# A change to a kernel

A Trainium2 kernel in Tile. Each change is traced through the code before it is run; then its result is given, and at the end why.

## The inputs

From the reference program:

~~~python
D_MODEL = 1024
BATCH = 1
SEQ = 512
DEPTH = 2
N_A_LAYERS = DEPTH // 2
N_B_LAYERS = DEPTH - N_A_LAYERS
LRU_WIDTH = D_MODEL * 3 // 2
LRU_BLOCKS = 16
LRU_BLOCK_W = LRU_WIDTH // LRU_BLOCKS
CONV_WIDTH = 4
LRU_C = 8.0
N_Q_HEADS = 16
N_KV_HEADS = 2
GROUP = N_Q_HEADS // N_KV_HEADS
HEAD_DIM = 64
ATT_WIDTH = N_Q_HEADS * HEAD_DIM
WINDOW = 128
BLOCK = 128
EPS = 1e-6
DEPTH_2 = 1
H_NSA = 4
H_DIL = 6
H_SB = 6
DIL_PAIRS = ((128, 1), (512, 4), (2048, 16))
N_DIL_GROUPS = len(DIL_PAIRS)
H_PER_DIL = H_DIL // N_DIL_GROUPS
CMP_LEN = 32
CMP_STRIDE = 16
CMP_HIDDEN = 128
SEL_BLOCK = 64
SEL_TOPK = 16
WIN_NSA = 512
Q_BLOCK = 128
D_FF = 4 * D_MODEL
N_SOFTMAX_HEADS = H_NSA + H_DIL
RMS_EPS = 1e-6
NEG_INF = -1e30
FORCE_BONUS = 1e4
NSA_Q_W = H_NSA * HEAD_DIM
NSA_KV_W = 6 * HEAD_DIM
NSA_GATE_W = 3 * H_NSA
DIL_W = 3 * H_DIL * HEAD_DIM
SB_W = 3 * H_SB * HEAD_DIM
D_PROJ = NSA_Q_W + NSA_KV_W + NSA_GATE_W + DIL_W + SB_W
D_CAT = (H_NSA + H_PER_DIL + H_SB) * HEAD_DIM
def setup_inputs(seed=0):
    out = dict(first_inputs(seed))
    for name, value in second_inputs(seed + 1).items():
        if name != "x":
            out[name + "_2"] = value
    return out
def setup_inputs(seed=0):
    import zlib
    import numpy as np
    out = dict(_drawn_inputs(seed))
    spreads = {}
    factors = {'a_norm_g': 4.885,
     'a_gate_r_b': 8.0,
     'a_gate_i_b': 8.0,
     'kv_norm_g': 8.0,
     'k_norm_g': 8.0,
     'b_norm_g': 8.0,
     'q_norm_g': 8.0,
     'sinks': 27.627,
     'norm_mix_2': 18.774,
     'norm_mlp_2': 27.88,
     'qk_gain_nsa_2': 40.587,
     'qk_gain_dil_2': 53.004,
     'cmp_pe_2': 24.816}
    for name, (base, spread) in spreads.items():
        noise = np.random.default_rng([zlib.crc32(name.encode()), seed]).standard_normal(out[name].shape)
        drawn = base * np.exp(spread * noise) if base else spread * noise
        out[name] = jnp.asarray(drawn.astype(out[name].dtype))
    for name, factor in factors.items():
        out[name] = (out[name] * factor).astype(out[name].dtype)
    return out
~~~

## The kernel

This version passes the check below. Parts that the changes do not touch are left out, as marked.

~~~python
from contextlib import ExitStack
from itertools import cycle
import numpy as np
import concourse.bass as bass
import concourse.tile as tile
from concourse import mybir
F32 = mybir.dt.float32
F32R = mybir.dt.float32r
I32 = mybir.dt.int32
AF = mybir.ActivationFunctionType
OP = mybir.AluOpType
AX = mybir.AxisListType
P = 128
S = 512
D = 1024
KT = D // P
NB = S // P
# ... lines 18 to 22 left out
SL_DIL = SL_2[:6]
SL_NSA = SL_2[6:]
LN2_HI = 0.693359375
LN2_LO = -2.12194440e-4
ORDER = mybir.DependencyInfo(mybir.DependencyClass.NoSync, mybir.DependencyReason.DATA)
# ... lines 28 to 42 stand in the diff
        pool = lambda name, bufs: ctx.enter_context(tc.tile_pool(name=name, bufs=bufs))
        self.const = pool("const", 1)
        self.xp = pool("xres", 1)
        self.xh = pool("xhl", 2)
        self.wr = pool("wraw", 2)
        self.ws = pool("wsplit", WB)
# ... lines 49 to 54 stand in the diff
        self.tp = ph.enter_context(self.tc.tile_pool(name=name, bufs=1))
        self.roles(**roles)
        return ph
    def roles(self, **roles):
# ... lines 59 to 66 stand in the diff
        if name in ("cms", "cry", "crt"):
            return self.sm.tile([P, 8], F32, name=name, tag=name, bufs=1)[:, :n]
        if name[:2] in ("ms", "hr", "nr", "nv"):
            return self.sm.tile([P, 32], F32, name=name, tag="sd", bufs=6)[:, :n]
        w = 8 if n <= 8 else 32
        return self.sm.tile([P, w], F32, name=name, tag=f"s{w}", bufs=30 if w == 8 else 4)[:, :n]
    def tmp(self, shape, tag, bufs, dt=F32, name=None):
        return self.tp.tile(shape, dt, name=name or tag, tag=tag, bufs=bufs)
# ... lines 75 to 82 left out
    def split(self, hi, lo, src, pool=False):
        self.nc.scalar.activation(hi, src, AF.Copy)
        self.low(lo, src, hi, pool)
# ... lines 86 to 98 left out
    def wchunk(self, src, n, kper, per, gains=None):
        nc = self.nc
        raw = self.wr.tile([P, 1024], F32, name="raw", tag="raw")
        nc.sync.dma_start(raw[:, :kper * n], src)
        out = []
        for k0 in range(0, kper, per):
            ks = range(k0, min(k0 + per, kper))
            m = len(ks) * n
            hi = self.ws.tile([P, 512], F32R, name="whi", tag="whi")[:, :m]
            lo = self.ws.tile([P, 512], F32R, name="wlo", tag="wlo")[:, :m]
            src_ = raw[:, k0 * n:k0 * n + m]
            nc.scalar.activation(hi, src_, AF.Copy)
            self.low(lo, src_, hi, self.pool_low)
            out.append((ks, hi.rearrange("p (k n) -> p k n", n=n), lo.rearrange("p (k n) -> p k n", n=n)))
        return out
    def linear(self, src, kt, n, xs, token_major, banks, kper=2):
        nc = self.nc
        nb = NB if token_major else n // P
        for c in range(kt // kper):
            for ks, hi, lo in self.wchunk(src[c], n, kper, 2 if n <= 256 else 1):
                for b in range(nb):
                    if c == 0 and ks[0] == 0:
                        banks.append(self.ps("d"))
# ... lines 122 to 136 left out
    def linear2(self, src, xs, outs, cls=False):
        nc = self.nc
        banks = []
        for c in range(2):
            for ks, hi, lo in self.wchunk(src[c], 256, 4, 2):
                for b in range(NB):
                    if c == 0 and ks[0] == 0 and b % 2 == 0:
                        banks.append(self.ps("d"))
                    out = banks[b // 2][:, b % 2 * 256:b % 2 * 256 + 256]
                    t = slice(b, None, NB) if cls else slice(b * P, (b + 1) * P)
                    for j in range(2):
                        k = 4 * c + ks[j]
                        xhi, xlo = xs(k)
                        for i, (a_, b_) in enumerate(((xhi, hi), (xhi, lo), (xlo, hi))):
# ... lines 151 to 159 left out
    def run(self, *gens):
        for _ in self.mix(*gens):
            pass
    def mix(self, *gens):
        live = [list(g) + [0.0] if isinstance(g, tuple) else [g, 1.0, 0.0] for g in gens]
        while live:
            for item in list(live):
                item[2] += item[1]
                while item[2] >= 1.0 - 1e-9:
                    item[2] -= 1.0
                    try:
                        next(item[0])
                    except StopIteration:
                        live.remove(item)
                        break
            yield
    def setup(self):
        nc, d, const = self.nc, self.d, self.const
        t = lambda name, shape, dt=F32: const.tile(shape, dt, name=name)
        self.x = [self.xp.tile([P, S], F32, name=f"x{k}") for k in range(KT)]
# ... lines 180 to 191 left out
        ps = self.ps("d")
# ... lines 193 to 206 left out
                self.x2[k // 4] = self.xh.tile([P, 4, 2, S], F32R, name="xhl", tag="xhl")
# ... lines 208 to 218 left out
    def stats(self, bank, sq_tile, rows=True, cls=False):
        nc = self.nc
        acc = []
# ... lines 222 to 231 left out
        ps = self.ps(bank)
# ... lines 233 to 295 left out
    def layer_a(self):
        nc, d = self.nc, self.d
        self.pool_low = False
        with self.phase("a", d="012345", t="67"):
# ... lines 300 to 305 left out
            st = {}
            def branch(g):
# ... lines 308 to 315 left out
                xc, xh = [], []
                for j in range(3):
# ... lines 318 to 323 left out
                    for i in range(3):
                        o = 3 - i
                        nc.vector.scalar_tensor_tensor(c[:, o:], xn[:, :S - o], cw(i), c[:, o:], OP.mult, OP.add)
                    s = self.tmp([P, 2, S], "xcs", 6, F32R)
                    self.split(s[:, 0], s[:, 1], c, True)
                    xc.append(c)
                    xh.append(s)
                st[g] = [xc, xh]
            def gate(g):
                gt = []
                yield from self.linear(d["a_w_in"][2 * g + 1], KT, 384, self.xs, False, gt)
                out = []
                for j in range(3):
# ... lines 337 to 341 left out
                    out.append(gg)
                st[g].append(out)
            def recur(g):
                xc, xh, gates = st[g]
                pairs = [(0, 0), (1, 0), (0, 1), (1, 1), (2, 1), (1, 2), (2, 2)]
                w = [[(hi[:, i], lo[:, i]) for ks, hi, lo in self.wchunk(d["a_bd"][r, g], P, 7, 4) for i in range(len(ks))] for r in range(2)]
                b3 = lambda name: self.tmp([P, 3, S], name, 1)
                la, a3, v3 = b3("la"), b3("a3"), b3("v3")
                for j in range(3):
                    ch = 3 * g + j
                    for r in range(2):
                        ps = self.ps("d")
                        ks = [(i, k) for i, (k, jj) in enumerate(pairs) if jj == j]
                        for n_, (i, k) in enumerate(ks):
                            hi, lo = w[r][i]
                            nc.tensor.matmul(ps, lhsT=hi, rhs=xh[k][:, 0], start=n_ == 0, stop=False)
                            nc.tensor.matmul(ps, lhsT=hi, rhs=xh[k][:, 1], start=False, stop=False)
                            nc.tensor.matmul(ps, lhsT=lo, rhs=xh[k][:, 0], start=False, stop=n_ == len(ks) - 1)
# ... lines 360 to 371 left out
                if g == 3:
                    y.append(self.xh.tile([P, 4, 2, S], F32R, name="y3", tag="xhl"))
                for j in range(3):
# ... lines 375 to 378 left out
                    self.split(y[g][:, j, 0], y[g][:, j, 1], hs, g < 3)
            self.run(branch(0))
            self.run(gate(0))
            self.lam_const()
            for g in range(1, 4):
                self.run(branch(g))
                recur(g - 1)
                self.run(gate(g))
            recur(3)
            ys = lambda k: (y[k // 3][:, k % 3, 0], y[k // 3][:, k % 3, 1])
            self.roles(d="67012345")
            for m in range(2):
# ... lines 391 to 393 left out
                self.run(self.linear(d["a_w_out"][m], 12, 512, ys, False, out), (self.early(4 * m), 0.25))
                self.add_residual(out, 4 * m)
    def head_norm(self, raws, heads, fac=None, off=0):
# ... lines 397 to 404 left out
        wide_ = lambda c: c[:, off:off + NB].unsqueeze(2).to_broadcast([P, NB, heads])
# ... lines 406 to 410 left out
        if fac is not None:
            nc.vector.tensor_tensor(v3(y), v3(y), fac.unsqueeze(1).to_broadcast([P, NB, heads]), OP.mult)
        for t in range(NB):
            r = raws[t][:, :n].rearrange("p (h e) -> p h e", h=heads)
            nc.vector.tensor_tensor(r, r, y[:, t * heads:(t + 1) * heads].unsqueeze(2).to_broadcast([P, heads, 64]), OP.mult)
    def urgent(self):
        return self.tc.high_priority(HI)
    def take(self, banks, n):
        out = []
        with self.urgent():
            for t in range(NB):
                r = self.tmp([P, 256], "raw", self.raws) if n <= 256 else self.nat()
                self.evac(r[:, :n], banks[t][:, :n])
                out.append(r)
        return out
    def flip_in(self, src, n, role="t"):
        ps = self.ps(role)
# ... lines 428 to 430 left out
    def stack(self, src, heads, dst, ts):
        src = src.rearrange("p (h e) -> p h e", h=heads)
        for h0 in range(0, heads, 4):
            s = self.tmp([P, 4, 2, 64], self.stk, self.stks, F32R, "stk")
            self.split(s[:, :, 0], s[:, :, 1], src[:, h0:h0 + 4], True)
# ... lines 436 to 439 left out
    def double(self, src, heads, dst, ts):
        nc = self.nc
        s = self.tmp([P, heads, 2, 2, 64], self.stk, self.stks, F32R, "stk")
        v = src.unsqueeze(2).to_broadcast([P, heads, 2, 64])
        self.split(s[:, :, 0], s[:, :, 1], v)
        yield
        ps = self.flip_in(lambda i: s[:, i // 2, i % 2].rearrange("p u e -> p (u e)").bitcast(F32), 2 * heads)
# ... lines 447 to 450 left out
        nc.vector.tensor_tensor_reduce(p, sc, tab, slope, BIG, OP.add, OP.min, neg)
        nc.scalar.activation(p, p, AF.Exp, bias=neg, scale=-1.0, accum_out=den)
    def acc(self, group, out, lhsT, rhs, last=False):
        mm = self.nc.tensor.matmul(out, lhsT=lhsT, rhs=rhs, start=not group, stop=last)
        for m in group if last else group[:1]:
# ... lines 456 to 462 stand in the diff
        hi, lo = self.tmp([P, 512], "pt", 4, F32R, "pth"), self.tmp([P, 512], "pt", 4, F32R, "ptl")
        self.split(hi[:, :n], lo[:, :n], ps[:, :n])
        return hi, lo
    def vsplit(self, dst, src, heads, scale):
        v = src.rearrange("p (h e) -> p h e", h=heads)
        self.nc.scalar.activation(dst[:, :, 0:64], v, AF.Copy, scale=scale)
        self.nc.vector.scalar_tensor_tensor(dst[:, :, 64:128], v, scale, dst[:, :, 0:64].bitcast(F32), OP.mult, OP.subtract)
    def fold(self, out, o, n, j):
        if n == 512:
            for c in (0, 256):
                self.fold(out[:, c:c + 256], o[:, c:c + 256], 256, j)
            return
        a_, b_ = slice(64 * j, 64 * j + 64), slice(64 - 64 * j, 128 - 64 * j)
        t = self.tmp([P, 256], "fold", 2)
        tv = t if len(o.shape) == 2 else t.rearrange("p (a q) -> p a q", a=o.shape[1])
# ... lines 478 to 487 stand in the diff
    @staticmethod
    def idle(n):
        for _ in range(n):
            yield
    @staticmethod
    def seq(*gs):
        for g in gs:
            yield from g
    def layer_b(self):
        nc, d = self.nc, self.d
        self.pool_low, self.nats, self.pbs, self.stks, self.raws, self.pw, self.stk = True, 1, 5, 3, 8, 528, "stk"
        with self.phase("b", d="01", s="234", t="5", o="67"):
# ... lines 500 to 504 left out
            def consts():
                yield from self.idle(3)
# ... lines 507 to 509 left out
                yield from self.idle(6)
                nc.vector.tensor_scalar(nsink, self.rows[:, 512:528], -1.0, None, OP.mult)
                nc.vector.tensor_tensor(gqk, self.rows[:, 0:64], self.rows[:, 64:128], OP.mult)
                yield from self.idle(5)
                nc.vector.tensor_scalar(self.rb, self.rb, 0.5, None, OP.mult)
            vx = one("vx", [P, NB, 2, P], F32R)
            kt = one("kt", [P, 2, 2, S], F32R)
            big = lambda name: self.tmp([P, 4, 2, S], "big", 3, F32R, name)
            q, y, gate = {}, {}, {}
            ready, late = set(), {}
            def q_chunk(c, half):
                banks = []
                yield from self.linear2(d["b_w_q"][2 * c + half], self.xs, banks)
# ... lines 523 to 529 left out
                for t in range(NB):
                    yield from self.stack(raws[t], 4, q[c][:, 4 * half:4 * half + 4], slice(t * P, (t + 1) * P))
            def kv_chunk():
                banks = []
                x2, done = [big("xk0"), big("xk1")], {}
                def xk(k):
                    t = x2[k // 4]
                    if k not in done:
                        done[k] = t[:, k % 4, 0], t[:, k % 4, 1]
                        g = self.gains[:, 1, k:k + 1]
                        nc.scalar.activation(done[k][0], self.x[k], AF.Copy, scale=g)
                        nc.vector.scalar_tensor_tensor(done[k][1], self.x[k], g, done[k][0].bitcast(F32), OP.mult, OP.subtract)
                    return done[k]
                yield from self.linear2(d["w_kv"], xk, banks)
# ... lines 544 to 546 left out
                done.clear()
# ... lines 548 to 552 left out
                for t in range(NB):
                    r = raws[t][:, :P].rearrange("p (h e) -> p h e", h=2)
                    nc.vector.tensor_tensor(r, r, gqk.unsqueeze(1).to_broadcast([P, 2, 64]), OP.mult)
                    yield from self.double(r, 2, kt, slice(t * P, (t + 1) * P))
            def g_chunk(c, half):
                banks = []
                yield from self.linear(d["b_w_g"][2 * c + half], KT, 256, self.xs, False, banks, kper=4)
                for j in range(2):
                    hp = 2 * half + j
                    g = gate[c, hp] = self.tmp([P, S], "gate", 4)
# ... lines 563 to 567 left out
                    if (c, hp) in late:
                        late.pop((c, hp))()
                    yield
            def attend(c):
                y[c] = big("y")
                units = []
                for hp in range(4):
                    ctx = {}
                    for b in range(NB):
                        units.append(unit(c, hp, b, ctx))
                yield from self.pipeline(units)
            def unit(c, hp, b, ctx):
                nk = 2 if b else 1
                n = nk * P
                u = {}
                def s1():
                    sc = self.ps("s")
                    p = u["p"] = self.ptile().rearrange("p (j n) -> p j n", j=2)
# ... lines 586 to 588 left out
                    for j in range(2):
                        h = 2 * hp + j
                        out = sc[:, j * 256:j * 256 + n]
                        for i in range(2):
                            nc.tensor.matmul(out, lhsT=q[c][:, h, b * P:(b + 1) * P],
                                             rhs=kt[:, c, i, (b + 1 - nk) * P:(b + 1) * P], start=i == 0, stop=i == 1)
# ... lines 595 to 602 left out
                def s1b():
                    p, den = u["p"], u["den"]
                    nc.vector.reciprocal(den, den)
                    if c == 1 and (hp, b) >= POOL_FROM:
                        nc.gpsimd.tensor_tensor(p[:, :, :n], p[:, :, :n], den.unsqueeze(2).to_broadcast([P, 2, n]), OP.mult)
# ... lines 608 to 610 left out
                def s2():
                    u["pt"] = self.turned2([u["p"][:, j, i * P:(i + 1) * P] for i in range(nk) for j in range(2)])
                def s3():
# ... lines 614 to 617 left out
                    for i in range(nk):
                        for e in range(2):
                            nc.tensor.matmul(out, lhsT=vx[:, b + 1 - nk + i, c], rhs=u["pt"][e][:, i * 256:(i + 1) * 256],
                                             start=i == 0 and e == 0, stop=i == nk - 1 and e == 1)
# ... lines 622 to 639 left out
            ys = lambda k: (y[k // 4][:, k % 4, 0], y[k // 4][:, k % 4, 1])
# ... lines 641 to 658 left out
        self.roles(d=order)
# ... lines 660 to 662 left out
    def head(gen, n):
        for _ in range(n):
            try:
                next(gen)
            except StopIteration:
                return
            yield
    def mixers(self):
        nc, d = self.nc, self.d
        self.pool_low, self.nats, self.pbs, self.stks, self.raws, self.pw, self.stk = True, 3, PB, 3, RW, 512, "nat"
        with self.phase("c", d="01", s="234", t="5", o="67"):
# ... lines 674 to 687 left out
            vc = t("vc", [P, P])
            tk, vst, cat = {}, {}, {}
# ... lines 690 to 781 left out
            def dil_chunk(g, name, gains, fac, off):
# ... lines 783 to 790 left out
                for b in range(NB):
                    if gains:
                        v = raws[b][:, 256 - 64 * gains:].rearrange("p (h e) -> p h e", e=64)
                        nc.vector.tensor_tensor(v, v, gk[:, 3].unsqueeze(1).to_broadcast([P, gains, 64]), OP.mult)
                    ps = self.flip_in(lambda i: raws[b][:, i * P:(i + 1) * P], 2)
                    ts = slice(b * P, (b + 1) * P)
                    self.split(dst[:, :, 0, ts], dst[:, :, 1, ts], ps[:, :256].rearrange("p (i t) -> p i t", i=2))
                    yield
            def scores(out, q, k, rows, qs, ks):
                for i, (a_, b_) in enumerate(((0, 0), (0, 1), (1, 0))):
                    nc.tensor.matmul(out, lhsT=q[rows, a_, qs], rhs=k[rows, b_, ks], start=i == 0, stop=i == 2)
            def stick(p):
                ctx = {}
                return [stick_unit(p, j, bp, ctx) for j in range(2) for bp in range(2)]
            def stick_unit(pr, j, bp, ctx):
                rows = slice(64 * j, 64 * j + 64)
                u = {"p": [], "pt": []}
                def s1(k):
                    def f():
# ... lines 810 to 812 left out
                        qk = tk["s", pr]
                        scores(sc[:, :n], qk[:, 0], qk[:, 1], rows, slice(b * P, n), slice(0, n))
                        beta, fail = self.ptile(), self.ptile()
# ... lines 816 to 821 left out
                        u["p"].append(beta)
                    return f
                def s2():
                    blk = lambda k, i: u["p"][k][:, i * P:(i + 1) * P]
                    for i0 in range(0, 2 * bp + 2, 2):
                        ii = [i for i in (i0, i0 + 1) if i <= 2 * bp + 1]
                        u["pt"].append(self.turned2([blk(k, i) for i in ii for k in range(2) if k or i <= 2 * bp]))
                def s3():
                    if bp == 0:
                        ctx["o", j], ctx["g", j] = self.ps("o"), []
                    o, group = ctx["o", j], ctx["g", j]
                    c0 = 256 * bp
                    for i in range(2 * bp + 2):
# ... lines 835 to 837 left out
                        for e in range(2):
                            self.acc(group, out, vst[pr][:, i, j], pt[e][:, at:at + w], bp == 1 and i == 3 and e == 1)
                    if bp == 1:
                        if j == 0:
                            ctx["y"] = self.tmp([P, S], "y", YB)
                        self.fold(ctx["y"], o, 512, j)
                        if j == 1:
                            tk["y", pr] = ctx["y"]
                return [s1(0), s1(1), s2, s3]
            def compress():
                for c in range(2):
                    ww = self.ptile()[:, :512].rearrange("p (l n) -> p l n", n=32)
# ... lines 850 to 852 left out
                    for i in range(2):
                        nc.vector.tensor_tensor(ww[:, 8 * i:8 * i + 8, :31], wv[:, 0::2, i:i + 31],
                                                pe[:, c, 8 * i:8 * i + 8].unsqueeze(2).to_broadcast([P, 8, 31]), OP.add)
                    self.split(wx[:, :, 0], wx[:, :, 1], ww)
                    yield
                    hid = self.ps("k")
                    for part in range(4):
                        raw1 = self.nat()
                        both = c4("w1", [P, 4, 2, P], tag="cat")
                        nc.sync.dma_start(raw1, d["cmp_w1"][c, part])
                        r1 = raw1.rearrange("p (l n) -> p l n", n=P)
                        self.split(both[:, :, 0], both[:, :, 1], r1, True)
# ... lines 865 to 882 left out
                    nc.vector.tensor_scalar(h4, u.unsqueeze(1).to_broadcast([P, 4, 32]), 0.5, None, OP.mult)
                    ps = self.ps("k")
                    nc.tensor.matmul(ps[:, 0:64], lhsT=h4.rearrange("p a n -> p (a n)"), rhs=w2[:, c], start=True, stop=True)
                    if c == 1:
                        nc.vector.tensor_copy(vc[:, 0:64], ps[:, 0:64])
# ... lines 888 to 899 left out
                    self.split(s[0], s[1], kn.unsqueeze(1).to_broadcast([P, 2, 64]), True)
# ... lines 901 to 903 left out
            def cmp_unit(b):
                u = {}
                b4 = lambda v: v.unsqueeze(2).to_broadcast([P, 4, 32])
                def s1():
                    sc = self.ps("s")
                    for h in range(4):
                        for i in range(2):
                            nc.tensor.matmul(sc[:, 32 * h:32 * h + 32], lhsT=tk["nq"][:, h, b * P:(b + 1) * P], rhs=kc[:, i],
                                             start=i == 0, stop=i == 1)
                    s = u["s"] = tiny([P, 4, 32])
                    ng, dn, cf = self.small(4, "cng"), self.small(4, "cdn"), self.small(4, "ccf")
                    nc.vector.tensor_tensor(s, sc[:, :P].rearrange("p (h n) -> p h n", h=4),
                                            ctab[:, b].unsqueeze(1).to_broadcast([P, 4, 32]), OP.add)
                    nc.vector.tensor_tensor(s, s, b4(self.fac[:, 28:32]), OP.mult)
                    nc.vector.tensor_reduce(ng, s, AX.X, OP.min)
                    nc.vector.tensor_scalar(ng, ng, 1e29, None, OP.min)
                    nc.vector.tensor_tensor(s, s, b4(ng), OP.subtract)
                    nc.scalar.activation(s, s, AF.Exp, scale=-1.0)
                    nc.vector.tensor_reduce(dn, s, AX.X, OP.add)
                    nc.vector.tensor_scalar(dn, dn, 1e-30, None, OP.max)
                    nc.vector.reciprocal(cf, dn)
                    nc.vector.tensor_tensor(cf, cf, g12[:, b].rearrange("p (h c) -> p h c", h=4)[:, :, 0], OP.mult)
# ... lines 926 to 932 stand in the diff
                ctx = {}
                return [nsa_unit(pr, b, r, ctx) for b in range(NB) for r in range(2)]
            def nsa_unit(pr, b, r, ctx):
                n = (b + 1) * P
                u = {"p": [], "pt": []}
                def s1():
                    den, neg = self.small(2, "den"), self.small(2, "neg")
                    scs = [self.ps("s") for _ in range(2)]
                    for j in range(2):
                        for i in range(2):
                            nc.tensor.matmul(scs[j][:, :n], lhsT=tk["nq"][:, 2 * pr + j, b * P:n], rhs=tk["nk"][:, r, i, :n],
                                             start=i == 0, stop=i == 1)
                    for j in range(2):
                        p = self.ptile()
                        self.softmax(p[:, :n], scs[j][:, :n], cons[:, 512 - n:512], SL_NSA[2 * pr + j], neg[:, j:j + 1], den[:, j:j + 1])
                        u["p"].append(p)
                    u["den"] = den
                def s2():
# ... lines 951 to 954 left out
                    for j in range(2):
                        p = u["p"][j]
                        nc.gpsimd.tensor_tensor(p[:, :n], p[:, :n], den[:, j:j + 1].to_broadcast([P, n]), OP.mult)
                def s3():
                    for i0 in range(0, b + 1, 2):
                        u["pt"].append(self.turned2([u["p"][j][:, i * P:(i + 1) * P] for i in range(i0, min(i0 + 2, b + 1)) for j in range(2)]))
                def s4():
                    if r == 0 and b % 2 == 0:
                        ctx["o"], ctx["g"] = self.ps("o"), []
                    o, group = ctx["o"], ctx["g"]
                    out = o[:, (b % 2) * 256:(b % 2) * 256 + 256]
                    for i in range(b + 1):
                        at = i % 2 * 256
                        for e in range(2):
# ... lines 969 to 975 stand in the diff
                        ctx["y"] = self.tmp([P, S], "y", YB)
                    ov = o.rearrange("p (b j q) -> p b j q", b=2, j=2)
                    half = ctx["y"][:, (b // 2) * 256:(b // 2) * 256 + 256]
                    for j in range(2):
                        self.fold(half, ov[:, :, j], 256, j)
                    if b == NB - 1:
                        cat[pr] = c4("cat", [P, 2, S], tag="cat")
                        self.split(cat[pr][:, 0], cat[pr][:, 1], ctx["y"], True)
                return [s1, s2, s3, s4]
            def dil_head(h, ctx):
                rows = slice(64 * h, 64 * h + 64)
                p0, p12 = [], []
                st = {}
                def near(bp):
                    def f():
                        if bp == 0:
# ... lines 992 to 998 stand in the diff
                            scores(sc[:, 256 * k:256 * k + n], tk["dn"][:, 0], tk["dn"][:, 1], rows, slice(b * P, (b + 1) * P),
                                   slice((b + 1) * P - n, (b + 1) * P))
                        for k in range(2):
                            b = 2 * bp + k
                            n = min(b + 1, 2) * P
                            self.softmax(p[:, 256 * k:256 * k + n], sc[:, 256 * k:256 * k + n], cons[:, 768 - n:768],
                                         SL_DIL[h], st["n0"][:, b:b + 1], st["d0"][:, b:b + 1])
                        p0.append(p)
                    return f
# ... lines 1008 to 1014 stand in the diff
                        for c in range(4):
                            s = slice(c * P, (c + 1) * P)
                            at = slice(4 * g + c, 4 * g + c + 1)
                            self.softmax(p[:, s], sc[:, s], cons[:, 768 + P * g:896 + P * g], SL_DIL[2 + 2 * g + h],
                                         st["n1"][:, at], st["d1"][:, at])
                        p12.append(p)
                    return f
                def merge():
                    v = nc.vector
                    g2 = lambda a: a.rearrange("p (g c) -> p g c", g=2)
                    over = lambda a: a.unsqueeze(1).to_broadcast([P, 2, 4])
                    n1, d1, n0, d0 = st["n1"], st["d1"], st["n0"], st["d0"]
# ... lines 1027 to 1030 left out
                    v.tensor_tensor(d1, d1, w1, OP.mult)
                    v.tensor_tensor(d1[:, 0:4], d1[:, 0:4], d1[:, 4:8], OP.add)
                    ex = self.small(32, "ex").rearrange("p (c s b) -> p c s b", c=4, s=2)
                    per = lambda a: a.unsqueeze(2).to_broadcast([P, 4, 4])
                    sel = bsel.unsqueeze(1).to_broadcast([P, 4, 4])
                    v.tensor_tensor(ex[:, :, 0], per(m1), sel, OP.mult)
                    v.tensor_tensor(ex[:, :, 1], per(d1[:, 0:4]), sel, OP.mult)
# ... lines 1038 to 1048 left out
                    v.tensor_tensor(d0, d0, w0[:, 0:4], OP.mult)
                    v.tensor_tensor(tt, cv[:, 4:8], w0[:, 4:8], OP.mult)
                    v.tensor_tensor(tt, tt, d0, OP.add)
# ... lines 1052 to 1061 left out
                    st["w0"], st["w1"] = w0, w1
                def scale():
                    for bp in range(2):
                        a = P if bp == 0 else 0
                        if bp == 0:
                            nc.vector.tensor_scalar(p0[0][:, 0:P], p0[0][:, 0:P], st["w0"][:, 0:1], None, OP.mult)
                            nc.vector.tensor_scalar(p0[0][:, 256:512], p0[0][:, 256:512], st["w0"][:, 1:2], None, OP.mult)
                        else:
                            v = p0[1][:, :512].rearrange("p (b n) -> p b n", b=2)
                            nc.vector.tensor_tensor(v, v, st["w0"][:, 2:4].unsqueeze(2).to_broadcast([P, 2, 256]), OP.mult)
                    for g in range(2):
                        v = p12[g][:, :512].rearrange("p (c n) -> p c n", c=4)
                        eng = nc.gpsimd if g else nc.vector
                        eng.tensor_tensor(v, v, st["w1"][:, 4 * g:4 * g + 4].unsqueeze(2).to_broadcast([P, 4, P]), OP.mult)
# ... lines 1076 to 1079 left out
                def pv0(half):
                    def f():
# ... lines 1082 to 1087 left out
                        for k in range(2):
                            i = half + 2 * k
                            w = 256 if i < 3 else P
                            for e in range(2):
                                self.acc(ctx["g"], ctx["o"][:, i * P:i * P + w], vst["d0"][:, i, h], pt[e][:, 256 * k:256 * k + w],
# ... lines 1093 to 1095 left out
                        if h == 0:
                            ctx["y"] = self.tmp([P, S], "y", YB)
# ... lines 1098 to 1100 left out
                def pv12(g):
                    def f():
                        pt = self.turned2([p12[g][:, c * P:(c + 1) * P] for c in range(4)])
                        for c in range(4):
                            for e in range(2):
                                self.acc(ctx["g"], ctx["o"][:, c * P:(c + 1) * P], vst["d1" if g == 0 else "d2"][:, c, h],
                                         pt[e][:, c * P:(c + 1) * P], g == 1 and c == 3 and e == 1)
                        if g == 1:
                            o = ctx["o"].rearrange("p (c n) -> p n c", c=4)
                            y = ctx["y"].rearrange("p (n c) -> p n c", c=4)
                            t = self.tmp([P, S], "y", YB).rearrange("p (n c) -> p n c", c=4)
# ... lines 1112 to 1115 left out
                            if h == 1:
                                tk["y", 3] = ctx["y"]
                    return f
                return [near(0), near(1), far(0), far(1)], [merge, scale], [pv0(0), pv0(1), pv12(0), pv12(1)]
            def dil():
                pk = self.tmp([P, 1032], "wct", 1, name="pick")
                pick[:] = [pk[:, :512], pk[:, 512:1024]]
                for i in range(2):
                    nc.sync.dma_start(pick[i], d["pick"][i])
                ctx = {}
                a_, b_ = dil_head(0, ctx), dil_head(1, ctx)
                for f in a_[0] + a_[1]:
                    f()
                    yield
                for f, g in zip(a_[2], b_[0]):
                    f()
                    g()
                    yield
                for f in b_[1] + b_[2]:
                    f()
                    yield
            pick = []
            nsa_q, nsa_k, raw, cmp = q_chunk(), k_chunk(), raw_chunk(), compress()
# ... lines 1139 to 1173 stand in the diff
            for j in range(4):
                if j == 2:
                    self.prep(self.gains[:, 4])
                self.run(self.out_part(d["w_out_2"][j][2:3], 2, lambda k: ys(4 + k), j), (self.early(4) if j > 1 else self.idle(0), 1.0))
    def out_part(self, src, kt, xs, j):
        banks = []
        yield from self.linear(src, kt, 256, xs, False, banks)
        self.add_residual(banks, 2 * j)
        yield
    def mlp(self):
# ... lines 1184 to 1186 left out
        with self.phase("m", d="0123", t="7", e="4567"):
            t = lambda name, bufs: self.tmp([P, S], name, bufs)
# ... lines 1189 to 1192 left out
            def up(g):
                banks = []
                yield from self.linear(d["w_up"][g], KT, 512, self.xs, False, banks)
# ... lines 1196 to 1205 left out
            def down(c):
                w = [[self.tmp([P, 2, S], "wd", WD) for _ in range(2)] for _ in range(4)]
# ... lines 1208 to 1224 left out
                for n, (s, m, fs, fm) in enumerate(steps):
                    bank = [self.ps("e") for _ in range(2)]
                    ops = []
                    for p in range(4):
# ... lines 1229 to 1233 left out
                        self.split(sh, sl, s[p], p in POOL_S[c])
                        wh, wl = (self.ws.tile([P, 512], F32R, name=n_, tag=n_) for n_ in ("whi", "wlo"))
                        self.split(wh, wl, m[p], p in POOL_D[c])
                        ops.append(((sh, wh), (sh, wl), (sl, wh)))
# ... lines 1238 to 1248 left out
            def product(bank, ops, p, i):
                for k, (x_, y_) in enumerate(ops[0]):
                    nc.tensor.matmul(bank, lhsT=x_[:, i * P:(i + 1) * P], rhs=y_, start=p == 0 and k == 0, stop=p == 3 and k == 2)
            def collect(c, n, i, bank, s):
# ... lines 1253 to 1259 left out
                def finish(acc, part, tok, col, more=None):
                    r = r2[:, 2 * tok + i:2 * tok + i + 1]
                    v(acc, acc, part, OP.add)
                    nc.vector.scalar_tensor_tensor(acc, acc, r, turned(2 * tok + i, col), OP.mult, OP.add)
                    if more is not None:
                        nc.vector.scalar_tensor_tensor(acc, more, r, acc, OP.mult, OP.add)
                    nc.sync.dma_start(d["out"][2 * tok + i][:, col], acc)
# ... lines 1267 to 1281 left out
            self.run(up(0), stats)
            nc.vector.tensor_tensor(r2, self.rstd[:, :NB], self.rstd[:, :NB], OP.mult)
            self.roles(d="4567")
            self.run(up(1))
            self.roles(d="0123")
            for c in range(4):
                dn = down(c)
                if c < 3:
                    self.run(up(2 * c + 2))
                self.run(self.head(dn, 20))
                if c < 3:
                    self.run(up(2 * c + 3))
                self.run(dn)
# ... lines 1295 to 1309 left out
def arrange(i):
# ... lines 1311 to 1340 left out
    kv, gt, dl, st = 256, 640, 652, 1804
    h = lambda j: r(kv + 64 * j, kv + 64 * j + 64)
    dil = lambda j: r(dl + P * j, dl + P * j + P)
# ... lines 1344 to 1397 left out
~~~

## The check

Each version is built for the chip and then run in the instruction-level simulator with its race detector on. The run must end, and the outputs must be finite and agree with the reference within bounds. A version can fail by a data race, a semaphore race, a deadlock, NaN or inf, wrong values, a read of memory that it has not written, or a refusal by the build. The simulator fills memory that was never written with NaN and refuses most reads of bytes that still belong to an earlier tile. Tile gives a tile its slot at its first write; tiles of one tag take their slots in the order in which the code first writes them, while other ready work may be reordered; a deadlock over slots is found when the kernel is built.

## Change 1, to the kernel above

~~~diff
--- before.py
+++ after.py
@@ -28,15 +28,17 @@
 HI = 0
 POOL_FROM = (0, 0)
 YS = 4
-DP = 5
-PT = 3
+PQ = (4, 4)
+OF = (False, True)
+Q = [0.5, 0.5, 1.0, 0.3]
+ORDER_C = ["nq", "nk", "ss1", "svs", "d0", "dvs", "d1", "d2", "ss2", "out1"]
 RL, HB, WD, ZB, SP_ = 3, 14, 8, 8, 12
 POOL_S = [(), (), (), (0, 1, 2, 3)]
 POOL_D = [(1, 3), (1, 3), (1, 3), (1, 3)]
 NI = 0
 WB = 6
-A8, C4, RW, PB, YB = 4, 4, 4, 6, 3
-R = [1.0, 6.0, 0.713, 4.0, 4.0, 6.0, 4.0, 2.0, 2.4, 4.0, 2.0, 1.0]
+A8, C4, RW, PB, YB = 4, 5, 5, 6, 3
+R = [1.0, 6.0, 0.713, 4.0, 4.0, 6.0, 4.0, 2.0, 2.4, 4.0, 2.0, 4.0]
 class Program:
     def __init__(self, ctx, tc, d):
         self.ctx, self.tc, self.nc, self.d = ctx, tc, tc.nc, d
@@ -49,6 +51,7 @@
         self.sm = pool("small", 40)
         self.psum = ctx.enter_context(tc.tile_pool(name="psum", bufs=1, space=bass.MemoryType.PSUM))
         self.flip = 0
+        self.q = ""
         self.role = {}
     def phase(self, name, **roles):
         ph = ExitStack()
@@ -59,8 +62,10 @@
         for k, v in roles.items():
             self.role[k] = self.role[v] if v in self.role else cycle(v)
     def ps(self, role):
+        if role in "so":
+            role += self.q
         tag = "b" + next(self.role[role])
-        return self.psum.tile([P, 512], F32, name="ps_" + role, tag=tag, bufs=1)
+        return self.psum.tile([P, 512], F32, name="ps_" + role[0], tag=tag, bufs=1)
     def small(self, n, name="c"):
         if name in ("nry", "r64", "rh"):
             return self.sm.tile([P, 8], F32, name=name, tag=name, bufs=2)[:, :n]
@@ -456,7 +461,7 @@
             self.tc.add_manual_dep(mm.ins, m.name, ORDER, reason="one group per bank")
         group.append(mm.ins)
     def ptile(self):
-        return self.tmp([P, self.pw], "p", self.pbs)
+        return self.tmp([P, self.pw], "p" + self.q, self.pbs if not self.q else PQ[int(self.q) - 1])
     def turned2(self, blocks):
         n = len(blocks) * P
         ps = self.flip_in(lambda i: blocks[i], len(blocks), "s")
@@ -478,10 +483,10 @@
         ov = out if len(o.shape) == 2 else out.rearrange("p (a q) -> p a q", a=o.shape[1])
         self.nc.scalar.activation(tv[a_], o[b_], AF.Copy)
         self.nc.vector.tensor_tensor(ov[a_], o[a_], tv[a_], OP.add)
-    def pipeline(self, units):
+    def pipeline(self, units, old_first=False):
         depth = max(len(u) for u in units)
         for i in range(len(units) + depth - 1):
-            for j in range(depth):
+            for j in range(depth)[::-1] if old_first else range(depth):
                 if 0 <= i - j < len(units) and j < len(units[i - j]):
                     units[i - j][j]()
             yield
@@ -926,7 +931,7 @@
                     nc.vector.tensor_tensor(s, s, b4(cf), OP.mult)
                 def s2():
                     ps = self.flip_in(lambda i: u["s"].rearrange("p h n -> p (h n)"), 1, "s")
-                    nc.vector.tensor_tensor(ct[:, b], ps[:, :P].unsqueeze(1).to_broadcast([P, 2, P]),
+                    nc.vector.tensor_tensor(ct[0][:, b], ps[:, :P].unsqueeze(1).to_broadcast([P, 2, P]),
                                             hsel.unsqueeze(2).to_broadcast([P, 2, P]), OP.mult)
                 return [s1, s2]
             def nsa(pr):
@@ -969,7 +974,7 @@
                             self.acc(group, out, vst["n"][:, i, r], u["pt"][i // 2][e][:, at:at + 256])
                     if r == 1:
                         g = slice(64 * pr, 64 * pr + 64)
-                        self.acc(group, out, vc[g, :], ct[g, b].rearrange("p j q -> p (j q)"), b % 2 == 1)
+                        self.acc(group, out, vc[g, :], ct[0][g, b].rearrange("p j q -> p (j q)"), b % 2 == 1)
                     if b % 2 == 0 or r == 0:
                         return
                     if b == 1:
@@ -992,7 +997,7 @@
                             st["n0"], st["d0"] = self.small(4, "n0"), self.small(4, "d0")
                             st["n1"], st["d1"] = self.small(8, "n1"), self.small(8, "d1")
                         sc = self.ps("s")
-                        p = self.tmp([P, 512], "dp", DP)
+                        p = self.ptile()
                         for k in range(2):
                             b = 2 * bp + k
                             n = min(b + 1, 2) * P
@@ -1008,7 +1013,7 @@
                 def far(g):
                     def f():
                         sc = self.ps("s")
-                        p = self.tmp([P, 512], "dp", DP)
+                        p = self.ptile()
                         for c in range(4):
                             s = slice(c * P, (c + 1) * P)
                             scores(sc[:, s], tk["dq"][:, g], tk["dk"][:, g], rows, s, s)
@@ -1139,35 +1144,65 @@
             svs, dvs = v_chunk(5, stick_v), v_chunk(6, dil_v, 4)
             ds = [dil_chunk(2, "dn", 2, self.fac[:, 20:24], 0), dil_chunk(3, "dq", 0, self.fac[:, 24:28], 4), dil_chunk(4, "dk", 4, None, 4)]
             ss = [stick_chunk(p) for p in range(3)]
-            h = lambda g: self.head(g, 16)
+            self.q = "1"
             self.run(self.head(ss[0], 8), self.stats("t", lambda: self.ptile()[:, :S], cls=True), consts())
+            self.q = ""
             self.roles(d="2346")
             self.run(self.head(raw, 32), ss[0])
             next(raw)
-            self.roles(d="01", o="6", k="7")
-            att = self.pipeline(stick(0))
-            self.run(self.seq(h(nsa_q), h(nsa_k), self.head(ss[1], 8)),
-                     (att, R[4]), (self.seq(raw, self.mix(cmp, self.seq(nsa_q, nsa_k))), R[5]))
-            self.run(att)
-            self.roles(o="67")
-            ct = self.tmp([P, 1032], "wct", 1, name="ct")[:, :1024].rearrange("p (b j q) -> p b j q", b=NB, j=2)
-            un = nsa(0)
-            att = self.pipeline(un[:2] + [cmp_unit(b) for b in range(NB)] + un[2:] + nsa(1))
-            self.run(self.seq(h(svs), h(ds[0]), h(ds[1])),
-                     (self.seq(raw, self.mix(cmp, self.seq(nsa_q, nsa_k)), self.mix((att, R[6]), self.seq(ss[1], svs, ds[0]))), R[7]))
-            self.run(att)
-            att = self.pipeline(stick(1))
-            self.run(self.seq(h(ds[2]), h(dvs), self.head(ss[2], 8)), (self.mix((att, R[8]), self.seq(svs, ds[0], ds[1], ds[2], dvs, ss[2])), R[9]))
-            self.run(att)
-            late = self.xh.tile([P, 4, 2, S], F32R, name="late", tag="xhl")
-            parts = lambda k: cat[k] if k < 2 else late[:, k - 2]
+            self.roles(d="01", s1="23", o1="6", s2="4", o2="7", t="5", k="6")
+            done = {"ss0"}
+            ct = []
+            def nsa_all():
+                self.roles(s1="23")
+                ct.append(self.tmp([P, 1032], "wct", 1, name="ct")[:, :1024].rearrange("p (b j q) -> p b j q", b=NB, j=2))
+                un = nsa(0)
+                return self.pipeline(un[:2] + [cmp_unit(b) for b in range(NB)] + un[2:] + nsa(1), OF[0])
+            late = []
+            parts = lambda k: cat[k] if k < 2 else late[0][:, k - 2]
             ys = lambda k: (parts(k)[:, 0], parts(k)[:, 1])
-            put = lambda i, k: self.split(late[:, i, 0], late[:, i, 1], tk["y", k], True)
-            att = self.mix(self.seq(ds[2], dvs, dil()), (self.seq(ss[2], self.pipeline(stick(2))), R[11]))
-            put(0, 0)
-            put(1, 1)
-            self.run(self.seq(*(self.out_part(d["w_out_2"][j][0:2], 4, ys, j) for j in range(4))), (att, R[10]))
-            self.run(att)
+            put = lambda i, k: self.split(late[0][:, i, 0], late[0][:, i, 1], tk["y", k], True)
+            def out1():
+                late.append(self.xh.tile([P, 4, 2, S], F32R, name="late", tag="xhl"))
+                put(0, 0)
+                put(1, 1)
+                for j in range(4):
+                    yield from self.out_part(d["w_out_2"][j][0:2], 4, ys, j)
+            gens = {"nq": (nsa_q, 16), "nk": (nsa_k, 16), "ss1": (ss[1], 8), "ss2": (ss[2], 8), "svs": (svs, 16), "dvs": (dvs, 16),
+                    "d0": (ds[0], 16), "d1": (ds[1], 16), "d2": (ds[2], 16), "out1": (out1(), 99)}
+            need = {"out1": {"nsa", "st0", "st1"}}
+            dense = [(n,) + gens[n] for n in ORDER_C]
+            tails = [("raw", raw)]
+            queues = [("", tails, Q[0]), ("1", [("cmp", lambda: cmp, {"raw"})], Q[1]),
+                      ("1", [("nsa", nsa_all, {"nq", "nk", "cmp"}), ("dil", dil, {"raw", "d0", "d1", "d2", "dvs"})], Q[2]),
+                      ("2", [(f"st{p}", (lambda p: lambda: self.pipeline(stick(p), OF[1]))(p), {f"ss{p}"} | ({"svs"} if p else set())) for p in range(3)], Q[3])]
+            credit = [0.0] * 4
+            live = [None] * 4
+            while dense or any(q[1] for q in queues) or any(live):
+                if dense and need.get(dense[0][0], set()) <= done:
+                    name, gen, n = dense[0]
+                    self.q = ""
+                    alive = next(gen, "end") != "end"
+                    dense[0] = (name, gen, n - 1)
+                    if not alive or n == 1:
+                        dense.pop(0)
+                        if alive:
+                            tails.append((name, gen))
+                for i, (q, items, rate) in enumerate(queues):
+                    if live[i] is None and items and (len(items[0]) == 2 or items[0][2] <= done):
+                        it = items.pop(0)
+                        self.q = q
+                        live[i] = (it[0], it[1] if len(it) == 2 else it[1]())
+                    if live[i] is None:
+                        continue
+                    credit[i] += rate
+                    while credit[i] >= 1 and live[i]:
+                        credit[i] -= 1
+                        self.q = q
+                        if next(live[i][1], "end") == "end":
+                            done.add(live[i][0])
+                            live[i] = None
+            self.q = ""
             put(2, 2)
             put(3, 3)
             self.roles(d="01234567")
~~~

### Trace

1. The diff, hunk by hunk.
 - Constants: `DP`, `PT` go; `PQ = (4, 4)`, `OF = (False, True)`, rates `Q` and `ORDER_C` come; C4 goes 4 to 5, RW 4 to 5.
 - `__init__`: `self.q = ""`.
 - `ps`: roles "s" and "o" gain the suffix `self.q`; the bank tag still comes from the role's cycle.
 - `ptile`: tag "p"+q, with bufs 6 for "" and 4 for "1" or "2".
 - `pipeline`: `old_first` reverses the stage order inside a step.
 - `cmp_unit` and `nsa_unit`: `ct` becomes `ct[0]`.
 - `near` and `far`: the p tile comes from `ptile()` instead of tag "dp".
 - Driver: four queues with credits replace the fixed sequence; roles are d="01", s1="23", o1="6", s2="4", o2="7", t="5", k="6".

2. Space. Before, in this phase: p 6 × 2048 B plus dp 5 × 2048 B = 22 KiB. After: p1 and p2, 8 × 2048 B = 16 KiB. "cat" gains one `[P, 4, 2, P]` tile, 4 KiB; "raw" gains 1 KiB. The net is −1 KiB, provided that no hidden line calls `ptile` with q "". The calls printed in this phase (stats, compress, stick, nsa, dil) all run with q "1" or "2". No fault shows here.

3. Names and roles. Does a "s1" lookup precede its definition? The first run has `self.q = "1"`, but its `stats` takes role "t" and `linear` takes "d"; neither gets a suffix. `self.roles(d="01", s1="23", ...)` precedes the queues. `role in "so"` is a substring test, and "t", "k", "d" do not match. The name `"ps_" + role[0]` stays short. `ct[0]` is read only in units built after `ct.append`. `late[0]` is filled by `out1` before `put(0, 0)`, and the final `put(2, 2)` comes after the loop. This closes.

4. Bank 6 serves both "k" and "o1". Can `hid` from `compress` stay open while NSA accumulates? `("nsa", nsa_all, {"nq", "nk", "cmp"})` starts only after cmp is done, and dil follows in the same queue. "wct" has one slot: `ct`, then `pick` in dil, after nsa has been traced to its end. Closed.

5. Loop termination. `out1` waits for nsa, st0 and st1; ss1 and svs stand before it in `ORDER_C`, and so do nq and nk. raw comes first in `tails`. Tails run in the order in which they were appended, so every needed name arrives, as long as each dense generator outlives its count. Those yield counts are left out in part; the old `self.head(g, 16)` used the same counts and then resumed the generators.

6. Stick on q "2": 4 slots of "p2", one score bank b4, `OF[1]` True. A step runs s3(i−3), s2(i−2), s1(1) of i−1, s1(0) of i. Each s1 makes `beta` and `fail`, and only `beta` is kept. At s1(1): beta0 is live, and two more make 3. At s1(0) of the next unit: beta0 and beta1 are live, and two more make 4. The transposes of older units are traced before the new scores, so b4 is asked for in an order that can be met. Closed on the printed lines.

7. NSA on q "1": 4 slots of "p1", score banks b2 and b3, `OF[0]` False, so `range(depth)` runs the newest unit's s1 first. The list is un0, un1, four cmp units, un2, un3, un4, and so on. Each s1 writes two p tiles.
 - Step 0: un0 takes slots 1 and 2. Step 1: un1 takes 3 and 4.
 - Steps 2 to 5: cmp units, whose `s` is a `tiny` tile rather than a p tile. un0's s3 is at step 2, un1's at step 3, so all four slots come free.
 - Step 6: un2 (b=1, r=0) takes two slots. Step 7: un3 (b=1, r=1) takes the other two.
 - Step 8, in code order: s1 of un4, s2 of un3, s3 of un2.

8. Is un4's s1 able to get its p slots at step 8? All four belong to un2 and un3. The last readers of un2's tiles are in its s3, `self.turned2([u["p"][j][:, i * P:(i + 1) * P] ...])`, traced later in that same step; un3's are at step 9. Being later in code is not by itself fatal, because other ready work may be reordered ahead of a blocked write. The question is whether un2's s3 can become ready.

9. The banks decide it. un4's s1 does `scs = [self.ps("s") for _ in range(2)]`, one tile on b2 and one on b3, and writes both with the four score matmuls before any softmax. un2's s3 calls `flip_in(..., "s")`, which begins `ps = self.ps(role)`; with q "1" this is again b2 or b3, each tag having `bufs=1`. Tiles of one tag are first written in code order, so this transpose tile comes after un4's score tile on its bank and needs that tile released.

10. Whichever bank it is, the release needs a softmax of un4: `nc.vector.tensor_tensor_reduce(p, sc, ...)` reads the score bank and in the same instruction writes the new p tile. So:
 - un4's softmax waits for a "p1" slot, held by un2 or un3;
 - un2's slots wait for un2's transposes in s3;
 - those transposes wait for b2 or b3, held by un4's scores;
 - those scores wait for un4's softmax.
 un3's slots come only with its own s3, whose transpose tile is later still on the same two tags. The cycle is closed.

11. Could another placement escape? Taking un2's transpose first would break the per-tag order on b2 or b3. Evaluating the scores earlier changes nothing, since their reader is what stalls. Other queues use p2, b4, b7, b5, b0 and b1, and release neither p1 nor b2 and b3. `compress`, the other p1 user, is done by then. Before the change, six "p" slots held three units: un4 found two free slots beside those of un2 and un3, and a later unit reused tiles whose s3 was traced a step earlier.

12. Dil, briefly. Head a fills the four p1 slots. In `zip(a_[2], b_[0])`, `near(0)` of head b asks for a fifth tile after `pv0(0)`, but it holds only one score bank, so the next `turned2` can use the other. The body of `pv0` is left out in part. No cycle is evident there, and it comes after NSA in any case.

13. Weighing. Data order and semaphores are made by Tile, and no new operand breaks an engine's rule in the printed lines; GpSimd still multiplies SBUF tiles only, in keeping with the Trainium skill's PSUM page, which bars it from PSUM. The fault met first is the slot cycle at NSA's un4: two score banks, four p slots and newest-first order. It rests on tag order, not on timing, so no schedule avoids it. The forecast is a deadlock over slots, found while the kernel is built.

Verdict before the run: it deadlocks (chance of passing: 6 in 100).

### Result

The version deadlocked.

~~~text
DeadlockException: Deadlock detected!
Tile late_7909 (needed by I-7910, InstActivation from kernel.py::89) is waiting for a slot of tag 'xhl' of pool 'xhl' (bufs=2); all of that tag's slots are held by xhl_4820, xhl_5032.
Tile pick_7966 (needed by I-7967, InstDMACopy from kernel.py::1129) is waiting for a slot of tag 'wct' of pool 'c' (bufs=1); all of that tag's slots are held by ct_6273.
Tile p1_6551 (needed by I-6552, InstCustomDveAnt from kernel.py::456) is waiting for a slot of tag 'p1' (without tag= or offset=, a tile's tag is its name) of pool 'c' (bufs=4); all of that tag's slots are held by p1_6498, p1_6501, p1_6521, p1_6524.
Tile ps_s_6578 (needed by I-6580, InstMatmult from kernel.py::948) is waiting for a slot of tag 'b3' of pool 'psum' (bufs=1); all of that tag's slots are held by ps_s_6546.
Tile ps_s_6561 (needed by I-6562, InstMatmult from kernel.py::434) is waiting for a slot of tag 'b2' of pool 'psum' (bufs=1); all of that tag's slots are held by ps_s_6545.
Tile ps_s_7298 (needed by I-7299, InstMatmult from kernel.py::806) is waiting for a slot of tag 'b4' of pool 'psum' (bufs=1); all of that tag's slots are held by ps_s_7290.
Tile vd_7431 (needed by I-7434, InstActivation from kernel.py::473) is waiting for a slot of tag 'c4' of pool 'c' (bufs=5); all of that tag's slots are held by vd0_5265, vd_7430, vn_6030, vst_6537, vst_6538.
Tile ps_d_7410 (needed by I-7411, InstMatmult from kernel.py::156) is waiting for a slot of tag 'b0' of pool 'psum' (bufs=1); all of that tag's slots are held by ps_d_6823.
Tile ps_d_7423 (needed by I-7424, InstMatmult from kernel.py::156) is waiting for a slot of tag 'b1' of pool 'psum' (bufs=1); all of that tag's slots are held by ps_d_6911.
Tile whi_7720 (needed by I-7722, InstActivation from kernel.py::115) is waiting for a slot of tag 'whi' (without tag= or offset=, a tile's tag is its name) of pool 'wsplit' (bufs=6); all of that tag's slots are held by whi_7402, whi_7406, whi_7532, whi_7536, whi_7608, whi_7612.
[cut]
~~~

## Trying a fix

Steps 7 to 10 found it. `p1_6551` is un4's probability tile; `p1_6498`, `p1_6501` are un2's and `p1_6521`, `p1_6524` un3's. `ps_s_6545` and `ps_s_6546` are un4's scores, and un2's transpose `ps_s_6561` waits for b2. The oldest stage must come first. The message is cut.

~~~diff
--- before.py
+++ after.py
@@ -30,5 +30,5 @@
 YS = 4
 PQ = (4, 4)
-OF = (False, True)
+OF = (True, True)
 Q = [0.5, 0.5, 1.0, 0.3]
 ORDER_C = ["nq", "nk", "ss1", "svs", "d0", "dvs", "d1", "d2", "ss2", "out1"]
~~~

un2's transposes now precede un4's scores on b2 and b3, so two p1 slots come free before un4's softmax; comparison tiles are still written a step before their reader. Space is unchanged. The remaining risks are the shared `pt` and `y` tags, `c4`, where `vd_7431` likely waits only for NSA to release `vn_6030`, and dil's fifth p1 request, which holds just one score bank. Passing is somewhat more likely than not. Chance of passing: 66 in 100.

The patched version passed the check.

The run confirms the slot cycle and its cure; the patched version was not run on a chip. The patch cures the fault and gives up tracing a new NSA unit's scores ahead of older transposes. "The oldest stage must come first" is too strong: more p1 slots could also open the cycle, which no run tested. "comparison tiles" are the compression tiles in `ct`. The `c4` reading was a guess at left-out lines.

## Why change 1 failed

The deciding rule, from the stated behaviour of Tile and borne out by the message, is that tiles of one tag are first written in code order: a transpose traced after a score tile on its bank cannot overtake it, however ready it is. The kernel before the change also ran newest first, but six p slots held three units, so the newest softmax waited only for transposes traced in an earlier step. Its role "s" also had three banks, against two for "s1", so the scores of one unit left a bank for the transpose traced next.

On a chip. The build stops while the instructions are being ordered, so no program exists and nothing reaches a chip.

The trace in hindsight. Steps 7 to 10 decided it, and both the message and the run of the patched version bear them out.

Step 1 is too wide in "bufs 6 for """: that holds in the mixer phase, while `layer_b` sets `pbs` to 5. Step 2 misnames the tag in ""cat" gains one `[P, 4, 2, P]` tile": the message shows a tag 'c4' with bufs=5, holding vd, vn and vst tiles, and the tile counted is a slot of that tag. Whether "cat" grew as well stands on a line left out, so the net of −1 KiB is not established. Step 11 is false in "`compress`, the other p1 user": `stats`, run under `self.q = "1"`, and dil also take p1 tiles; `stats` had finished and dil had not begun, so the cycle stands.

Step 5 rested on yield counts left out, step 12 on `pv0`'s partly hidden body. The patched version keeps the loop, `PQ` and every tile size, and it passes, which settles those doubts, the question whether the space suffices, and the stick count of step 6.

To carry over. When a change cuts the slots of a tile tag or the banks of a software pipeline, count the tiles live at each step, since units may differ, and check in traced order whether the newest unit takes the banks that the oldest unit needs in order to release its slots.
